# A change to a kernel

A Trainium2 kernel in raw Bass. Each change is traced through the code before it is run; then its result is given, and at the end why.

## The inputs

From the reference program:

~~~python
D_MODEL = 2048
BATCH = 1
SEQ = 256
DEPTH = 1
MIX_WIDTH = D_MODEL
DIFF_WIDTH = MIX_WIDTH // 2
SB_WIDTH = MIX_WIDTH - DIFF_WIDTH
DIFF_HEADS = 4
DIFF_QK_DIM = DIFF_WIDTH // (2 * DIFF_HEADS)
DIFF_V_DIM = 2 * DIFF_QK_DIM
SB_HEADS = 8
SB_HEAD_DIM = SB_WIDTH // SB_HEADS
D_FF = ((8 * D_MODEL // 3 + 255) // 256) * 256
ROPE_THETA = 500000.0
ROPE_DIM = DIFF_QK_DIM // 4
Q_BLOCK = 128
EPS = 1e-5
DIFF_QK_COLS = DIFF_HEADS * DIFF_QK_DIM
DIFF_V_COLS = DIFF_HEADS * DIFF_V_DIM
IN_COLS = 4 * DIFF_QK_COLS + DIFF_V_COLS + 3 * SB_WIDTH
kernel_name = "hybrid_diffattn_stickbreaking_macaron"
_drawn_inputs = setup_inputs
def setup_inputs(seed: int = 0) -> dict:
    key = jax.random.key(seed)
    ks = jax.random.split(key, 24)
    f32 = jnp.float32
    nrm = lambda k, shape, s: jax.random.normal(k, shape, f32) * s
    gain = lambda k, n: 1.0 + 0.01 * jax.random.normal(k, (DEPTH, n), f32)
    return {
        "x": jax.random.normal(ks[0], (BATCH, SEQ, D_MODEL), f32),
        "ffn1_norm": gain(ks[1], D_MODEL),
        "ffn1_w_gate": nrm(ks[2], (DEPTH, D_MODEL, D_FF), D_MODEL ** -0.5),
        "ffn1_w_up": nrm(ks[3], (DEPTH, D_MODEL, D_FF), D_MODEL ** -0.5),
        "ffn1_w_down": nrm(ks[4], (DEPTH, D_FF, D_MODEL), D_FF ** -0.5),
        "mix_norm": gain(ks[5], D_MODEL),
        "w_in": nrm(ks[6], (DEPTH, D_MODEL, IN_COLS), D_MODEL ** -0.5),
        "q_norm": gain(ks[7], DIFF_QK_DIM),
        "k_norm": gain(ks[8], DIFF_QK_DIM),
        "lambda_q1": nrm(ks[9], (DEPTH, DIFF_QK_DIM), 0.1),
        "lambda_k1": nrm(ks[10], (DEPTH, DIFF_QK_DIM), 0.1),
        "lambda_q2": nrm(ks[11], (DEPTH, DIFF_QK_DIM), 0.1),
        "lambda_k2": nrm(ks[12], (DEPTH, DIFF_QK_DIM), 0.1),
        "subln": gain(ks[13], DIFF_V_DIM),
        "w_out": nrm(ks[14], (DEPTH, MIX_WIDTH, D_MODEL), MIX_WIDTH ** -0.5),
        "ffn2_norm": gain(ks[15], D_MODEL),
        "ffn2_w_gate": nrm(ks[16], (DEPTH, D_MODEL, D_FF), D_MODEL ** -0.5),
        "ffn2_w_up": nrm(ks[17], (DEPTH, D_MODEL, D_FF), D_MODEL ** -0.5),
        "ffn2_w_down": nrm(ks[18], (DEPTH, D_FF, D_MODEL), D_FF ** -0.5),
        "final_norm": gain(ks[19], D_MODEL),
    }
def setup_inputs(seed=0):
    import zlib
    import numpy as np
    out = dict(_drawn_inputs(seed))
    spreads = {}
    factors = {'ffn1_norm': 8.0,
     'mix_norm': 5.838,
     'q_norm': 23.653,
     'k_norm': 23.969,
     'lambda_q1': 3.513,
     'subln': 64.0,
     'ffn2_norm': 44.51,
     'final_norm': 33.894,
     'lambda_q2': 6.841,
     'lambda_k2': 3.734}
    for name, (base, spread) in spreads.items():
        noise = np.random.default_rng([zlib.crc32(name.encode()), seed]).standard_normal(out[name].shape)
        drawn = base * np.exp(spread * noise) if base else spread * noise
        out[name] = __import__('jax').numpy.asarray(drawn.astype(out[name].dtype))
    for name, factor in factors.items():
        out[name] = (out[name] * factor).astype(out[name].dtype)
    return out
~~~

## The kernel

This version passes the check below. Parts that the changes do not touch are left out, as marked.

~~~python
from contextlib import ExitStack
import concourse.bass as bass
from concourse import mybir
F32 = mybir.dt.float32
F32R = mybir.dt.float32r
ALU = mybir.AluOpType
ACT = mybir.ActivationFunctionType
AX_X = mybir.AxisListType.X
P = 128
STRIP = 256
EPS = 1e-5
LAMBDA_INIT = 0.2
NEG = -1e30
# ... lines 14 to 20 left out
NORM_MIX, NORM_FFN2, NORM_FINAL = 1, 2, 3
def columns(table):
    at, out = 0, {}
# ... lines 24 to 27 left out
def hybrid_layer(nc, x_t, params, consts, ffn1_gate, ffn1_up, ffn1_down, w_in, w_out,
# ... lines 29 to 31 left out
    T = x_t.shape[2]
    KB = D // P
    NS = D // STRIP
# ... lines 35 to 37 left out
    phases = []
    s = g = r = 0
    ff_parts = []
    at = 0
# ... lines 42 to 61 left out
    for n, ph in enumerate(phases):
# ... lines 63 to 72 left out
    sb = lambda kind, p: (("sb_v", 4 + p, sb0 + 2 * (SBW // STRIP) + p) if kind == "v" else
                          ("sb_qk", 2 * p + (kind == "k"), sb0 + (kind == "k") * (SBW // STRIP) + p))
# ... lines 75 to 99 stand in the diff
        def sem(name):
            return ctx.enter_context(nc.semaphore(name))
        x_res = sbuf("x_res", [NS, 2, T])
        x_split = sbuf("x_split", [NS, 2, 2, T], F32R)
        h_split = sbuf("h_split", [NS, 2, 2, T], F32R)
# ... lines 105 to 107 left out
        strip_sum = sbuf("strip_sum", [2, 2, T])
        squares = sbuf("squares", [2, 2, T])
# ... lines 110 to 116 stand in the diff
        param_at, param_n = columns(PARAM_COLS)
        const_sb = sbuf("const_sb", [const_n])
        param_sb = sbuf("param_sb", [param_n])
# ... lines 120 to 127 stand in the diff
        lam_diff = sbuf("lam_diff", [1])
        neg_lam = sbuf("neg_lam", [1])
        warm = sbuf("warm", [2])
        qk = sbuf("qk", [4, 2, T])
        v = sbuf("v", [2, 2, STRIP])
# ... lines 133 to 147 stand in the diff
        first_squares = [qk[:, st, :, :] for st in range(4)] + [head_out[:, h, :, :] for h in range(2)] + \
                        [squares[:, h, :, :] for h in range(2)]
        psum = ctx.enter_context(nc.psum_tensor("psum", [P, 8, 512], F32))
# ... lines 151 to 167 left out
        psum_freed = sem("psum_freed")
# ... lines 169 to 180 left out
        norm_mean = sem("norm_mean")
        norm_power = sem("norm_power")
        norm_diag = sem("norm_diag")
        norm_spread_done = sem("norm_spread_done")
        norm_ready = sem("norm_ready")
        prepared = sem("prepared")
# ... lines 187 to 193 left out
        lam_exped = sem("lam_exped")
# ... lines 195 to 209 stand in the diff
        max_step = sem("max_step")
        exped = sem("exped")
        weight_step = sem("weight_step")
        first_map_scaled = sem("first_map_scaled")
# ... lines 214 to 227 stand in the diff
        sb_abs = sem("sb_abs")
        sb_z = sem("sb_z")
# ... lines 230 to 244 left out
        used_value = lambda c: USED_CREDIT + c + 1
# ... lines 246 to 256 stand in the diff
            a, b = int(first), n - int(last)
# ... lines 258 to 268 left out
        def both(ap):
            return ap.unsqueeze(1).broadcast_to([ap.shape[0], 2, ap.shape[1]])
# ... lines 271 to 314 left out
        def _(pool):
# ... lines 316 to 326 left out
            def power(out, in_, done):
                nc.gpsimd.tensor_tensor(out, in_, const("minus_half").broadcast_to(out.shape), ALU.pow).then_inc(done, 1)
            def norm_rstd(n):
                pool.wait_ge(norm_mean, n + 1)
# ... lines 331 to 365 stand in the diff
            norm_rstd(NORM_FINAL)
            pool.wait_ge(x_hi_made, 8 * NORM_FINAL + NS)
            pool.wait_ge(norm_ready, NORM_FINAL + 1)
# ... lines 369 to 372 left out
        def _(act):
# ... lines 374 to 489 left out
            def sb_hi_parts(p):
                act.wait_ge(sb_values_done, p + 1)
                nc.scalar.activation(h_split[:, 4 + p, :, 0, :], psum[:, 4:6, 0:256], ACT.Copy).then_inc(sb_hi, 1)
# ... lines 493 to 501 stand in the diff
                        nc.scalar.activation(lam_exp[:, :], psum[:, 4, 0:2], ACT.Exp).then_inc(lam_exped, 1)
# ... lines 503 to 512 left out
                def scale_first_map(p):
                    act.wait_ge(exped, 2 * p + 2)
                    act.wait_ge(weight_step, 3 * p + 1)
                    for h in range(2):
                        for b, (lo, hi) in enumerate(((0, 128), (128, 384))):
                            ins = nc.scalar.activation(prob[:, h, lo:hi], prob[:, h, lo:hi], ACT.Copy,
                                                       scale=inv_sum[:, h, b:b + 1])
                    ins.then_inc(first_map_scaled, 1)
# ... lines 521 to 535 stand in the diff
                    act.wait_ge(sb_scores_done, p + 1)
                    got = psum[:, 4:6, 0:384]
                    nc.scalar.activation(softplus, got, ACT.Abs, scale=SCALE).then_inc(sb_abs, 1)
                    nc.scalar.activation(z, got, ACT.Copy, scale=SCALE).then_inc(sb_z, 1)
                    act.wait_ge(sb_abs, p + 1)
                    nc.scalar.activation(softplus, softplus, ACT.Exp, scale=-1.0).then_inc(sb_log, 1)
# ... lines 542 to 546 left out
                for cc, kind, n in pe_steps:
                    if kind == "scores":
                        after[cc + 2].append((exps_1, n))
                        after[cc + 3].append((exps_2, n))
# ... lines 551 to 560 stand in the diff
                        after[cc].append((sb_exp, n))
                    if kind == "sb_values" and cc < 48:
                        after[cc].append((sb_hi_parts, n))
                for m, (kind, n, _) in enumerate(mix_strips):
                    s = ph["s0"] + m
                    for half in range(2):
                        cc = 2 * m + half
                        if half:
                            if kind in ("diff_qk", "sb_qk"):
                                copy_lo(s, m % 2, 1.0)
                            else:
                                act.wait_ge(chunk_used, used_value(2 * s + 1))
                                act.wait_ge(psum_freed, freed_value(s - 1))
                                act.wait_ge(norm_power, NORM_MIX + 1)
                                for b in range(2):
                                    ins = nc.scalar.activation(lo_sum[:, m % 2, b, :], psum[:, 2 * (m % 2) + b, 256:512],
                                                               ACT.Copy, scale=rstd_tok[:, b:b + 1])
# ... lines 578 to 587 stand in the diff
# ... lines 588 to 592 left out
        def _(dve):
# ... lines 594 to 625 left out
            def norm_means(n):
                dve.wait_ge(norm_done, n + 1)
                nc.vector.tensor_scalar(mean_sq[:, 0:2], psum[:, 4:6, 0], 1.0 / D, EPS, ALU.mult, ALU.add).then_inc(norm_mean, 1)
                if n != NORM_FINAL:
                    clear_sum()
            def norm_diagonal(n):
# ... lines 632 to 641 stand in the diff
                dve.wait_ge(norm_ready, n + 1)
            dve.wait_ge(params_landed, 16)
            lam = param("lambda").rearrange("p (a b) -> p a b", b=2)
            nc.vector.tensor_tensor(lam_in[:, :], lam[:, :, 0], lam[:, :, 1], ALU.mult).then_inc(lam_ready, 1)
            nc.vector.tensor_scalar(subln_gain[:, :], param("subln"), 1.0 - LAMBDA_INIT, None, ALU.mult)
            for st in range(NS):
# ... lines 648 to 653 left out
                cols = slice(2 * q * STRIP, 2 * (q + 1) * STRIP)
                nc.vector.tensor_tensor(w_split[:, c, 1, cols], w_raw[:, c, cols], w_split[:, c, 0, cols].bitcast(F32),
                                        ALU.subtract).then_inc(lo_made if q % 2 else even_lo, 1)
# ... lines 657 to 666 stand in the diff
                dve.wait_ge(lam_ready, 2)
                nc.vector.tensor_scalar(neg_lam[:, :], lam_diff[:, :], -LAMBDA_INIT, None, ALU.add).then_inc(lam_ready, 1)
# ... lines 669 to 740 left out
            def sb_lo_parts(p):
                dve.wait_ge(sb_hi, p + 1)
                nc.vector.tensor_tensor(h_split[:, 4 + p, :, 1, :], psum[:, 4:6, 0:256],
# ... lines 744 to 771 stand in the diff
                    stt(prob[:, :, :], psum[:, 4:8, 0:384], SCALE, mask, ALU.mult, ALU.add).then_inc(scored, 1)
                def maxima(p):
                    dve.wait_ge(scored, p + 1)
# ... lines 775 to 790 left out
                def weights(p):
                    dve.wait_ge(weight_step, 3 * p + 2)
                    dve.wait_ge(first_map_scaled, p + 1)
                    for h in range(2):
                        for b, (lo, hi) in enumerate(((0, 128), (128, 384))):
                            ins = stt(prob[:, h, lo:hi], prob[:, 2 + h, lo:hi], inv_sum[:, 2 + h, b:b + 1],
# ... lines 797 to 819 stand in the diff
# ... lines 820 to 828 left out
                def sb_exponent(p):
                    dve.wait_ge(sb_sums_done, p + 1)
                    nc.vector.tensor_tensor(sb_weight, z, psum[:, 6:8, 0:384], ALU.subtract).then_inc(sb_expo, 1)
                    dve.wait_ge(sb_expo, 2 * p + 1)
# ... lines 833 to 854 stand in the diff
                        after[cc].append((sb_exponent, n))
                    if kind == "sb_values" and cc < 48:
                        after[cc].append((sb_lo_parts, n))
                for cc, kind, n in pe_steps:
                    if kind == "scores":
                        after[cc].append((masked, n))
# ... lines 861 to 869 stand in the diff
                    for half in range(2):
                        cc = 2 * m + half
# ... lines 872 to 879 stand in the diff
                                    out = v[:, b, n % 2, :] if kind == "diff_v" else v[:, b, 0, :]
# ... lines 881 to 884 left out
                                ins.then_inc(psum_freed, 1)
# ... lines 886 to 901 stand in the diff
            dve.wait_ge(x_hi_made, 8 * NORM_FINAL + NS)
            for lo, hi in DVE_OUT:
                nc.vector.tensor_tensor(x_blocks[:, lo:hi, :], x_blocks[:, lo:hi, :],
                                        rstd[:, :].unsqueeze(1).broadcast_to([P, hi - lo, T]), ALU.mult).then_inc(out_ready, 1)
        @block.tensor
        def _(pe):
# ... lines 908 to 961 left out
            def x_strips(n, second):
                return lambda k: (x_ready, 8 * n + (HALF_K * second + k) // 2 + 1) if k % 2 == 0 else None
            def wait_banks(kind, n):
                for e in sorted(before[(kind, n)]):
                    pe.wait_ge(*bank_freed[e[0]](e[1]))
            def norm(n):
# ... lines 968 to 976 left out
                if n == NORM_FINAL:
                    for b in range(2):
                        pe.wait_ge(last_squared, b + 1)
# ... lines 980 to 996 stand in the diff
                    s = ph["s0"] + 2 * i
                    pe.wait_ge(psum_freed, s + 1)
# ... lines 999 to 1011 left out
            def residual(ph):
# ... lines 1013 to 1019 left out
                def body(i):
                    for j in range(2):
# ... lines 1022 to 1037 left out
                            merged_chunk(2 * s + 1, 2 * j + 1, j, kn, True, h_block(1), last_ready, last_block)
# ... lines 1039 to 1051 stand in the diff
                for c in range(4):
# ... lines 1053 to 1064 left out
            def weighted_values(out, v0, v1, weights):
                mm(out, v0, weights[:, 0:T], start=True, stop=False)
                return mm(out[:, P:T], v1, weights[:, T:384], start=False, stop=True)
            def values(p):
                pe.wait_ge(turn_copied, p + 1)
                pe.wait_ge(v_ready, 2 * p + 2)
# ... lines 1071 to 1089 stand in the diff
                for h in range(2):
                    q, k = qk[:, 0, h, :], qk[:, 1, h, :]
                    mm(psum[:, 4 + h, 0:T], k[:, 0:P], q, start=True, stop=True)
# ... lines 1093 to 1110 left out
            def lambda_sums(_):
                pe.wait_ge(lam_ready, 1)
# ... lines 1113 to 1121 stand in the diff
                    for half in range(2):
                        if half == 0:
# ... lines 1124 to 1130 stand in the diff
            for ph in phases:
# ... lines 1132 to 1137 stand in the diff
    import numpy as np
    key, tok = np.arange(P), np.arange(256)
    c = {"ones": np.ones((P, P)), "ident": np.eye(P), "tri": key[:, None] >= key[None, :]}
    diag = np.where(key[:, None] >= key[None, :], 0.0, NEG)
    c["causal"] = np.concatenate([diag, np.zeros((P, P)), diag], axis=1)
    after = key[None, :] > key[:, None]
# ... lines 1144 to 1157 left out
    blocks = width // P
    x_t = np.ascontiguousarray(np.asarray(x)[0].T.reshape(blocks, P, tokens).transpose(1, 0, 2))
    column = lambda a: np.asarray(a).reshape(-1, P).T
    swapped = lambda a: np.concatenate([np.asarray(a)[..., 16:32], np.asarray(a)[..., 0:16], np.asarray(a)[..., 32:]], axis=-1)
# ... lines 1162 to 1173 left out
    got = r.results[0]["out_t"]
    return np.ascontiguousarray(got.transpose(1, 0, 2).reshape(width, tokens).T)[None]
~~~

## The check

Each version is built for the chip and then run in the instruction-level simulator with its race detector on. The run must end, and the outputs must be finite and agree with the reference within bounds. A version can fail by a data race, a semaphore race, a deadlock, NaN or inf, wrong values, a read of memory that it has not written, or a refusal by the build. The simulator fills memory that was never written with NaN and refuses most reads of bytes that still belong to an earlier tile.

## Change 1, to the kernel above

~~~diff
--- before.py
+++ after.py
@@ -75,25 +75,28 @@
     for kind, p in (("q", 0), ("k", 0), ("v", 0), ("q", 1), ("k", 1), ("v", 1),
                     ("q", 2), ("k", 2), ("q", 3), ("k", 3), ("v", 2), ("v", 3)):
         mix_strips.append(sb(kind, p))
-    pe_steps = [(1, "norm", NORM_MIX), (2, "norm_spread", NORM_MIX), (3, "qk_norm", 0), (4, "qk_spread", 0)]
-    for n, m in enumerate((1, 2, 3, 6, 7, 8, 9), start=1):
-        pe_steps += [(2 * m + 2, "qk_norm", n), (2 * m + 3, "qk_spread", n)]
+    pe_steps = [(1, "norm", NORM_MIX), (2, "norm_spread", NORM_MIX)]
+    qk_strip = (0, 1, 2, 3, 6, 7, 8, 9)
+    for n, m in enumerate(qk_strip):
+        pe_steps.append((2 * m + 3, "qk_turn", n))
     pe_steps.append((11, "lambda", 0))
     for p in range(2):
         pe_steps += [(12 * p + 10, "scores", p), (12 * p + 15, "turn", p), (12 * p + 16, "values", p),
-                     (12 * p + 17, "out_norm", p), (12 * p + 18, "out_spread", p)]
+                     (12 * p + 18, "out_turn", p)]
     for p, (a, b, c) in enumerate(((29, 31, 33), (34, 36, 38), (40, 42, 46), (44, 46, 48))):
         pe_steps += [(a, "sb_scores", p), (b, "sb_sums", p), (c, "sb_values", p)]
-    rank = {"values": 0, "sb_values": 0, "qk_spread": 0, "out_spread": 0}
+    rank = {"values": 0, "sb_values": 0, "qk_turn": 0, "out_turn": 0}
     pe_steps.sort(key=lambda e: (e[0], rank.get(e[1], 1)))
-    banks = {"lambda": "X", "norm": "X", "norm_spread": "Y", "qk_norm": "X", "qk_spread": "Y", "scores": "XY",
-             "turn": "X", "values": "Y", "out_norm": "X", "out_spread": "Y", "sb_scores": "X", "sb_sums": "Y", "sb_values": "X"}
+    bank_sets = {"lambda": "4", "norm": "45", "norm_spread": "6", "scores": "4567", "turn": "45", "values": "67",
+                 "out_turn": "45", "sb_scores": "45", "sb_sums": "67", "sb_values": "45"}
+    qk_bank = lambda n: 6 if n % 2 == 0 else 4
+    banks_of = lambda step: str(qk_bank(step[1])) if step[0] == "qk_turn" else bank_sets[step[0]]
     order = [("norm", 0), ("norm_spread", 0)] + [e[1:] for e in pe_steps]
     order += [(kind, n) for n in (NORM_FFN2, NORM_FINAL) for kind in ("norm", "norm_spread")]
     before = {}
     for n, step in enumerate(order):
-        before[step] = {next(e for e in reversed(order[:n]) if b in banks[e[0]])
-                        for b in banks[step[0]] if any(b in banks[e[0]] for e in order[:n])}
+        before[step] = {next(e for e in reversed(order[:n]) if b in banks_of(e))
+                        for b in banks_of(step) if any(b in banks_of(e) for e in order[:n])}
     with ExitStack() as ctx:
         def sbuf(name, shape, dt=F32):
             return ctx.enter_context(nc.sbuf_tensor(name, [P, *shape], dt))
@@ -110,7 +113,7 @@
         silu_out = sbuf("silu_out", [2, T])
         square_sum = sbuf("square_sum", [2, T])
         mean_sq = sbuf("mean_sq", [4])
-        diag = sbuf("diag", [4, P])
+        diag = sbuf("diag", [2, P])
         rstd = sbuf("rstd", [T])
         rstd_tok = sbuf("rstd_tok", [2])
         const_at, const_n = columns(CONST_COLS)
@@ -120,8 +123,10 @@
         const = lambda name: const_sb[:, const_at[name][0]:const_at[name][1]]
         param = lambda name: param_sb[:, param_at[name][0]:param_at[name][1]]
         gain = param("gain").rearrange("p (n k) -> p n k", n=4)
-        cos_gain = sbuf("cos_gain", [2, T])
-        sin_gain = sbuf("sin_gain", [2, T])
+        rope_gain = sbuf("rope_gain", [2, 2, T])
+        rope_tok = sbuf("rope_tok", [2, 2, 2, 32])
+        rest_gain = sbuf("rest_gain", [2])
+        eps_mean = sbuf("eps_mean", [2, 2])
         subln_gain = sbuf("subln_gain", [2])
         lam_in = sbuf("lam_in", [2])
         lam_exp = sbuf("lam_exp", [2])
@@ -133,15 +138,20 @@
         prob = sbuf("prob", [4, 384])
         prob_t = sbuf("prob_t", [2, 384])
         head_out = sbuf("head_out", [2, 2, T])
-        roped = sbuf("roped", [2, 2, T])
-        partner = sbuf("partner", [2, T])
-        head_mean = sbuf("head_mean", [4])
-        head_rstd = sbuf("head_rstd", [4])
+        normed = sbuf("normed", [2, 2, T])
+        turned_cos = sbuf("turned_cos", [2, 2, 32])
+        turned_sin = sbuf("turned_sin", [2, 2, 32])
+        head_sq = sbuf("head_sq", [2, 4])
+        out_sq_sum = sbuf("out_sq_sum", [4])
+        head_mean = sbuf("head_mean", [2, 4])
+        head_rstd = sbuf("head_rstd", [2, 4])
+        out_mean_sq = sbuf("out_mean_sq", [4])
+        out_rstd = sbuf("out_rstd", [4])
         seg_max = sbuf("seg_max", [4, 3])
         neg_max = sbuf("neg_max", [4, 2])
         exp_sum = sbuf("exp_sum", [4, 2])
         inv_sum = sbuf("inv_sum", [4, 2])
-        out_sq = prob[:, 0:3, :].rearrange("p a b -> p (a b)")[:, 0:1024].rearrange("p (h d t) -> p h d t", h=2, d=2)
+        out_sq = prob[:, 0:3, :].rearrange("p a b -> p (a b)")[:, 0:1024].rearrange("p (h b d) -> p h b d", h=2, b=2)
         z = prob[:, 0:2, :]
         softplus = prob[:, 2:4, :]
         sb_weight = prob_t[:, :, :]
@@ -195,15 +205,15 @@
         mix_scaled = sem("mix_scaled")
         v_ready = sem("v_ready")
         qk_squared = sem("qk_squared")
-        qk_cosined = sem("qk_cosined")
-        qk_normed = sem("qk_normed")
+        rope_turned = sem("rope_turned")
+        rope_ready = sem("rope_ready")
+        eps_ready = sem("eps_ready")
         qk_mean_done = sem("qk_mean_done")
-        qk_partnered = sem("qk_partnered")
-        qk_sined = sem("qk_sined")
+        qk_products = sem("qk_products")
         qk_roped = sem("qk_roped")
         qk_power_done = sem("qk_power_done")
-        qk_diag = sem("qk_diag")
-        qk_spread_done = sem("qk_spread_done")
+        qk_normed = sem("qk_normed")
+        qk_turned = sem("qk_turned")
         qk_ready = sem("qk_ready")
         scores_done = sem("scores_done")
         scored = sem("scored")
@@ -214,14 +224,11 @@
         turned = sem("turned")
         turn_copied = sem("turn_copied")
         values_done = sem("values_done")
-        out_copied = sem("out_copied")
         out_squared = sem("out_squared")
-        out_summed = sem("out_summed")
         out_mean = sem("out_mean")
         out_power_done = sem("out_power_done")
-        out_diag = sem("out_diag")
-        out_spread_done = sem("out_spread_done")
         out_normed = sem("out_normed")
+        out_turned = sem("out_turned")
         out_hi = sem("out_hi")
         diff_ready = sem("diff_ready")
         sb_scores_done = sem("sb_scores_done")
@@ -246,11 +253,10 @@
         freed_value = lambda s: FREED_CREDIT + s + 1
         bank_freed = {
             "lambda": lambda n: (lam_exped, 1), "norm": lambda n: (norm_mean, n + 1),
-            "norm_spread": lambda n: (norm_ready, n + 1), "qk_spread": lambda n: (qk_ready, n + 1),
-            "out_spread": lambda n: (out_normed, n + 1),
-            "qk_norm": lambda n: (qk_mean_done, n + 1), "scores": lambda n: (scored, n + 1),
-            "turn": lambda n: (turn_copied, n + 1), "values": lambda n: (out_squared, n + 1),
-            "out_norm": lambda n: (out_mean, n + 1), "sb_scores": lambda n: (sb_z, n + 1),
+            "norm_spread": lambda n: (norm_ready, n + 1), "qk_turn": lambda n: (qk_ready, n + 1),
+            "out_turn": lambda n: (diff_ready, n + 1), "scores": lambda n: (scored, n + 1),
+            "turn": lambda n: (turn_copied, n + 1), "values": lambda n: (out_normed, n + 1),
+            "sb_scores": lambda n: (sb_z, n + 1),
             "sb_sums": lambda n: (sb_expo, 2 * n + 1), "sb_values": lambda n: (sb_ready, n + 1),
         }
         def loop(eng, n, body, first=False, last=False, unroll=1):
@@ -331,35 +337,16 @@
                 power(rstd_tok[:, :], mean_sq[:, 0:2], norm_power)
             norm_rstd(0)
             norm_rstd(NORM_MIX)
-            pool.wait_ge(prepared, 2)
-            def rotary(n):
-                pool.wait_ge(mix_scaled, n + 1)
-                if n > 1:
-                    pool.wait_ge(qk_ready, n - 1)
-                nc.gpsimd.tensor_tensor(roped[:, n % 2, :, :], strip_sum[:, n % 2, :, :], both(cos_gain[:, (n % 4) // 2, :]),
-                                        ALU.mult).then_inc(qk_cosined, 1)
-                pool.wait_ge(qk_partnered, n + 1)
-                nc.gpsimd.tensor_tensor(partner[0:32, :, :], partner[0:32, :, :], both(sin_gain[0:32, (n % 4) // 2, :]),
-                                        ALU.mult).then_inc(qk_sined, 1)
-                pool.wait_ge(qk_cosined, n + 1)
-                pool.wait_ge(qk_sined, n + 1)
-                nc.gpsimd.tensor_tensor(roped[0:32, n % 2, :, :], roped[0:32, n % 2, :, :], partner[0:32, :, :],
-                                        ALU.add).then_inc(qk_roped, 1)
             def qk_power(n):
                 pool.wait_ge(qk_mean_done, n + 1)
-                power(head_rstd[:, :], head_mean[:, :], qk_power_done)
+                power(head_rstd[:, n % 2, :], head_mean[:, n % 2, :], qk_power_done)
             def out_power(p):
                 pool.wait_ge(out_mean, p + 1)
-                power(head_rstd[:, :], head_mean[:, :], out_power_done)
-            for n in range(4):
-                rotary(n)
-                qk_power(n)
-            for n in range(4, 6):
-                rotary(n)
+                power(out_rstd[:, :], out_mean_sq[:, :], out_power_done)
+            for n in range(6):
                 qk_power(n)
             out_power(0)
             for n in range(6, 8):
-                rotary(n)
                 qk_power(n)
             out_power(1)
             norm_rstd(NORM_FFN2)
@@ -493,9 +480,19 @@
             def mix(ph):
                 after = {cc: [] for cc in range(48)}
                 def qk_square(n):
-                    act.wait_ge(mix_scaled, n + 1)
-                    nc.scalar.activation(squares[:, n % 2, :, :], strip_sum[:, n % 2, :, :],
-                                         ACT.Square).then_inc(qk_squared, 1)
+                    j = qk_strip[n] % 2
+                    act.wait_ge(psum_freed, freed_value(ph["s0"] + qk_strip[n]))
+                    for b in range(2):
+                        for h in range(2):
+                            cols = slice(h * P, (h + 1) * P)
+                            ins = nc.scalar.activation(squares[:, j, b, cols], strip_sum[:, j, b, cols], ACT.Square,
+                                                       accum_out=head_sq[:, n % 2, 2 * b + h:2 * b + h + 1])
+                    ins.then_inc(qk_squared, 1)
+                def qk_gain(n):
+                    act.wait_ge(qk_turned, n + 1)
+                    kind = (n % 4) // 2
+                    nc.scalar.activation(qk[:, n % 4, :, :], psum[:, qk_bank(n), :].rearrange("p (h t) -> p h t", h=2),
+                                         ACT.Copy, scale=rest_gain[:, kind:kind + 1]).then_inc(qk_ready, 1)
                 def exps(p, maps):
                     if (p, maps[0]) == (0, 0):
                         act.wait_ge(lam_ones, 1)
@@ -521,15 +518,18 @@
                 def turn_copy(p):
                     act.wait_ge(turned, p + 1)
                     nc.scalar.activation(prob_t[:, :, :], psum[:, 4:6, 0:384], ACT.Copy).then_inc(turn_copied, 1)
-                def out_copy(p):
+                def out_square(p):
                     act.wait_ge(values_done, p + 1)
-                    got = psum[:, 6:8, :].rearrange("p h (d t) -> p h d t", d=2)
-                    nc.scalar.activation(head_out[:, :, :, :], got, ACT.Copy).then_inc(out_copied, 1)
-                    nc.scalar.activation(out_sq, got, ACT.Square).then_inc(out_squared, 1)
+                    for h in range(2):
+                        for b in range(2):
+                            ins = nc.scalar.activation(out_sq[:, h, b, :], psum[:, 6 + h, b * T:(b + 1) * T], ACT.Square,
+                                                       accum_out=out_sq_sum[:, 2 * h + b:2 * h + b + 1])
+                    ins.then_inc(out_squared, 1)
                 def out_hi_parts(p):
-                    act.wait_ge(out_normed, p + 1)
+                    act.wait_ge(out_turned, p + 1)
+                    got = psum[:, 4:6, :].rearrange("p h (d t) -> p h d t", d=2)
                     for d in range(2):
-                        ins = nc.scalar.activation(h_split[:, 2 * p:2 * p + 2, d, 0, :], head_out[:, :, d, :], ACT.Copy,
+                        ins = nc.scalar.activation(h_split[:, 2 * p:2 * p + 2, d, 0, :], got[:, :, d, :], ACT.Copy,
                                                    scale=subln_gain[:, d:d + 1])
                     ins.then_inc(out_hi, 1)
                 def sb_logs(p):
@@ -551,10 +551,12 @@
                         after[cc + 4].append((scale_first_map, n))
                     if kind == "turn":
                         after[cc].append((turn_copy, n))
+                    if kind == "qk_turn":
+                        after[cc].append((qk_gain, n))
                     if kind == "values":
-                        after[cc].append((out_copy, n))
-                    if kind == "out_spread":
-                        after[cc + 1].append((out_hi_parts, n))
+                        after[cc].append((out_square, n))
+                    if kind == "out_turn":
+                        after[cc].append((out_hi_parts, n))
                     if kind == "sb_scores":
                         after[cc].append((sb_logs, n))
                     if kind == "sb_sums":
@@ -578,10 +580,8 @@
                                 ins.then_inc(lo_copied, 1)
                         c = 2 * ph["s0"] + cc + 2
                         hi_parts(c, c // 4, c % 4, HALF_K)
-                        if half and kind == "diff_qk" and m:
+                        if half and kind == "diff_qk":
                             qk_square(n)
-                        if cc == 2:
-                            qk_square(0)
                         for task, p in after[cc]:
                             task(p)
             for ph in phases:
@@ -632,10 +632,13 @@
                 if n == 0:
                     dve.wait_ge(norm_consts_landed, 16)
                 dve.wait_ge(norm_power, n + 1)
-                diagonal(2, rstd_tok[:, :], norm_diag)
-            def diagonal(blocks, values, done):
-                nc.vector.tensor_tensor(diag[:, 0:blocks, :], const("ident").unsqueeze(1).broadcast_to([P, blocks, P]),
-                                        values.unsqueeze(2).broadcast_to([P, blocks, P]), ALU.mult).then_inc(done, 1)
+                nc.vector.tensor_tensor(diag[:, :, :], const("ident").unsqueeze(1).broadcast_to([P, 2, P]),
+                                        rstd_tok[:, :].unsqueeze(2).broadcast_to([P, 2, P]), ALU.mult).then_inc(norm_diag, 1)
+            def eps_means():
+                dve.wait_ge(norm_mean, NORM_MIX + 1)
+                nc.vector.tensor_scalar(eps_mean[:, :, :], mean_sq[:, 0:2].unsqueeze(2).broadcast_to([P, 2, 2]), EPS, None,
+                                        ALU.mult).then_inc(eps_ready, 1)
+                dve.wait_ge(eps_ready, 1)
             def norm_copy(n):
                 dve.wait_ge(norm_spread_done, n + 1)
                 nc.vector.tensor_copy(rstd[:, :], psum[:, 6, 0:T]).then_inc(norm_ready, 1)
@@ -657,10 +660,18 @@
             def prepare():
                 dve.wait_ge(consts_landed, 16)
                 for n, name in enumerate(("q_norm", "k_norm")):
-                    nc.vector.tensor_scalar(cos_gain[:, n, :], const("cos"), param(name), None, ALU.mult)
                     swapped = param_at[("q_swapped", "k_swapped")[n]]
-                    nc.vector.tensor_scalar(sin_gain[0:32, n, :], const("sin")[0:32, :], param_sb[0:32, swapped[0]:swapped[1]],
+                    nc.vector.tensor_scalar(rope_gain[0:32, n, 0, :], const("cos")[0:32, :], param(name)[0:32, :], None, ALU.mult)
+                    nc.vector.tensor_scalar(rope_gain[0:32, n, 1, :], const("sin")[0:32, :], param_sb[0:32, swapped[0]:swapped[1]],
                                             None, ALU.mult).then_inc(prepared, 1)
+                    nc.vector.tensor_copy(rest_gain[:, n:n + 1], param(name))
+                dve.wait_ge(prepared, 2)
+                nc.vector.memset(rest_gain[0:32, :], 1.0).then_inc(prepared, 1)
+            def copy_rope():
+                dve.wait_ge(rope_turned, 1)
+                nc.vector.tensor_copy(rope_tok[:, :, :, :, :].rearrange("p n c b d -> p (n c b d)"),
+                                      psum[:, 6, 0:256]).then_inc(rope_ready, 1)
+                dve.wait_ge(rope_ready, 1)
             def finish_lambda():
                 dve.wait_ge(lam_exped, 1)
                 nc.vector.tensor_tensor(lam_diff[:, :], lam_exp[:, 1:2], lam_exp[:, 0:1], ALU.subtract).then_inc(lam_ready, 1)
@@ -744,28 +755,36 @@
                                         h_split[:, 4 + p, :, 0, :].bitcast(F32), ALU.subtract).then_inc(sb_ready, 1)
             def mix(ph):
                 after = {cc: [] for cc in range(50)}
-                def partners(n):
-                    dve.wait_ge(mix_scaled, n + 1)
-                    if n:
-                        dve.wait_ge(qk_roped, n)
-                    swap = [(i + 16) % 32 for i in range(32)]
-                    nc.vector.stream_shuffle(partner[0:32, :, :].rearrange("p h t -> p (h t)"),
-                                             strip_sum[0:32, n % 2, :, :].rearrange("p h t -> p (h t)"),
-                                             swap).then_inc(qk_partnered, 1)
+                def by_head(j):
+                    return strip_sum[:, j, :, :].rearrange("p b (h d) -> p b h d", h=2)
+                def qk_rope(n):
+                    j = qk_strip[n] % 2
+                    u = by_head(j)
+                    kind = (n % 4) // 2
+                    table = lambda c, d0, d1: rope_tok[:, kind, c, :, d0:d1].unsqueeze(2).broadcast_to([P, 2, 2, d1 - d0])
+                    dve.wait_ge(psum_freed, freed_value(ph["s0"] + qk_strip[n]))
+                    nc.vector.tensor_tensor(turned_cos[:, :, :, :], u[:, :, :, 0:32], table(0, 0, 32), ALU.mult)
+                    nc.vector.tensor_tensor(turned_sin[:, :, :, 0:16], u[:, :, :, 16:32], table(1, 0, 16), ALU.mult)
+                    nc.vector.tensor_tensor(turned_sin[:, :, :, 16:32], u[:, :, :, 0:16], table(1, 16, 32),
+                                            ALU.mult).then_inc(qk_products, 1)
                 def qk_means(n):
-                    dve.wait_ge(qk_normed, n + 1)
-                    nc.vector.tensor_scalar(head_mean[:, :], psum[:, 4, 0:4], 1.0 / P, EPS,
-                                            ALU.mult, ALU.add).then_inc(qk_mean_done, 1)
-                def qk_diagonal(n):
+                    dve.wait_ge(qk_squared, n + 1)
+                    stt(head_mean[:, n % 2, :].rearrange("p (b h) -> p b h", b=2),
+                        head_sq[:, n % 2, :].rearrange("p (b h) -> p b h", b=2), 1.0 / P, eps_mean[:, :, :],
+                        ALU.mult, ALU.add).then_inc(qk_mean_done, 1)
+                    j = qk_strip[n] % 2
+                    dve.wait_ge(qk_products, n + 1)
+                    nc.vector.tensor_tensor(by_head(j)[:, :, :, 0:32], turned_cos[:, :, :, :], turned_sin[:, :, :, :],
+                                            ALU.add).then_inc(qk_roped, 1)
+                def qk_normalize(n):
+                    j = qk_strip[n] % 2
                     dve.wait_ge(qk_power_done, n + 1)
-                    diagonal(4, head_rstd[:, :], qk_diag)
-                def spread_rstd():
-                    return psum[:, 6, :].rearrange("p (h t) -> p h t", h=2)
-                def qk_finish(n):
-                    dve.wait_ge(qk_spread_done, n + 1)
                     dve.wait_ge(qk_roped, n + 1)
-                    nc.vector.tensor_tensor(qk[:, n % 4, :, :], roped[:, n % 2, :, :], spread_rstd(),
-                                            ALU.mult).then_inc(qk_ready, 1)
+                    if n > 1:
+                        dve.wait_ge(qk_turned, n - 1)
+                    nc.vector.tensor_tensor(normed[:, n % 2, :, :].rearrange("p b (h d) -> p b h d", h=2), by_head(j),
+                                            head_rstd[:, n % 2, :].rearrange("p (b h) -> p b h", b=2).unsqueeze(3).broadcast_to(
+                                                [P, 2, 2, P]), ALU.mult).then_inc(qk_normed, 1)
                 def masked(p):
                     dve.wait_ge(scores_done, p + 1)
                     mask = const("causal").unsqueeze(1).broadcast_to([P, 4, 384])
@@ -797,23 +816,19 @@
                                       prob[:, h, lo:hi], ALU.mult, ALU.add)
                     ins.then_inc(weight_step, 1)
                 def out_means(p):
-                    dve.wait_ge(out_summed, p + 1)
-                    nc.vector.tensor_scalar(head_mean[:, :], psum[:, 4, 0:4], 1.0 / (2 * P), EPS, ALU.mult,
+                    dve.wait_ge(out_squared, p + 1)
+                    nc.vector.tensor_scalar(out_mean_sq[:, :], out_sq_sum[:, :], 1.0 / (2 * P), EPS, ALU.mult,
                                             ALU.add).then_inc(out_mean, 1)
-                def out_diagonal(p):
+                def out_normalize(p):
                     dve.wait_ge(out_power_done, p + 1)
-                    diagonal(4, head_rstd[:, :], out_diag)
-                def out_finish(p):
-                    dve.wait_ge(out_spread_done, p + 1)
-                    dve.wait_ge(out_copied, p + 1)
-                    for h in range(2):
-                        ins = nc.vector.tensor_tensor(head_out[:, h, :, :], head_out[:, h, :, :], both(psum[:, 6, h * T:(h + 1) * T]),
-                                                      ALU.mult)
-                    ins.then_inc(out_normed, 1)
+                    nc.vector.tensor_tensor(head_out[:, :, :, :], psum[:, 6:8, :].rearrange("p h (b d) -> p h b d", b=2),
+                                            out_rstd[:, :].rearrange("p (h b) -> p h b", h=2).unsqueeze(3).broadcast_to(
+                                                [P, 2, 2, T]), ALU.mult).then_inc(out_normed, 1)
                 def out_lo_parts(p):
                     dve.wait_ge(out_hi, p + 1)
+                    got = psum[:, 4:6, :].rearrange("p h (d t) -> p h d t", d=2)
                     for d in range(2):
-                        ins = stt(h_split[:, 2 * p:2 * p + 2, d, 1, :], head_out[:, :, d, :], subln_gain[:, d:d + 1],
+                        ins = stt(h_split[:, 2 * p:2 * p + 2, d, 1, :], got[:, :, d, :], subln_gain[:, d:d + 1],
                                   h_split[:, 2 * p:2 * p + 2, d, 0, :].bitcast(F32), ALU.mult, ALU.subtract)
                     ins.then_inc(diff_ready, 1)
                 def diagonals(ap):
@@ -833,22 +848,19 @@
                     nc.vector.tensor_tensor(diagonals(sb_weight), diagonals(sb_weight), on_diagonals("strict_neg"),
                                             ALU.add).then_inc(sb_expo, 1)
                 early = {cc: [] for cc in range(50)}
-                for cc, kind, n in sorted(pe_steps, key=lambda e: (e[0], e[1] != "out_spread", e[1] != "qk_norm")):
+                for cc, kind, n in pe_steps:
                     if kind == "norm":
                         early[cc].append((norm_means, n))
                         after[cc].append((norm_diagonal, n))
-                    if kind == "qk_norm":
-                        early[cc].append((qk_means, n))
-                        after[cc].append((qk_diagonal, n))
-                        after[cc - 1].insert(0, (partners, n))
-                    if kind == "qk_spread":
-                        after[cc].append((qk_finish, n))
-                    if kind == "out_norm":
-                        early[cc].append((out_means, n))
-                        after[cc].append((out_diagonal, n))
-                    if kind == "out_spread":
-                        after[cc].append((out_finish, n))
-                        after[cc + 2].append((out_lo_parts, n))
+                    if kind == "qk_turn":
+                        after[cc - 2].append((qk_rope, n))
+                        early[cc - 1].append((qk_means, n))
+                        after[cc - 1].append((qk_normalize, n))
+                    if kind == "values":
+                        early[cc + 1].append((out_means, n))
+                        after[cc + 1].append((out_normalize, n))
+                    if kind == "out_turn":
+                        after[cc + 1].append((out_lo_parts, n))
                     if kind == "sb_scores":
                         after[cc].append((sb_softplus, n))
                     if kind == "sb_sums":
@@ -861,9 +873,9 @@
                         after[cc + 1].append((maxima, n))
                         after[cc + 3].append((inverses, n))
                         after[cc + 4].append((weights, n))
-                def mix_scale(kind, n, j):
-                    out = strip_sum[:, j, :, :] if kind == "diff_qk" else qk[:, n % 2, :, :]
-                    nc.vector.tensor_tensor(out, strip_sum[:, j, :, :], both(rstd[:, :]), ALU.mult).then_inc(mix_scaled, 1)
+                def mix_scale(n, j):
+                    nc.vector.tensor_tensor(qk[:, n % 2, :, :], strip_sum[:, j, :, :], both(rstd[:, :]),
+                                            ALU.mult).then_inc(mix_scaled, 1)
                 for m, (kind, n, _) in enumerate(mix_strips):
                     s = ph["s0"] + m
                     j = m % 2
@@ -872,8 +884,8 @@
                         if half:
                             if kind in ("diff_qk", "sb_qk"):
                                 add_halves(s, j)
-                                if m:
-                                    mix_scale(kind, n, j)
+                                if kind == "sb_qk":
+                                    mix_scale(n, j)
                             else:
                                 dve.wait_ge(lo_copied, s + 1)
                                 for b in range(2):
@@ -886,16 +898,19 @@
                         c = 2 * ph["s0"] + cc + 2
                         for task, p in early[cc]:
                             task(p)
+                        if cc == 1:
+                            eps_means()
                         lo_parts(c, c % 4, HALF_K)
                         if cc == 2:
                             norm_copy(NORM_MIX)
-                            mix_scale("diff_qk", 0, 0)
                         for task, p in after[cc]:
                             task(p)
             for ph in phases:
                 {"ffn_in": ffn_in, "residual": residual, "mix": mix}[ph["kind"]](ph)
                 if ph is phases[1]:
                     prepare()
+                if ph is phases[3]:
+                    copy_rope()
             norm_means(NORM_FINAL)
             norm_diagonal(NORM_FINAL)
             norm_copy(NORM_FINAL)
@@ -980,17 +995,22 @@
                         for t in range(2):
                             ins = add(squares[:, 1, b, :], t, False, b == 1)
                 ins.then_inc(norm_done, 1)
-            def spread(kind, n, blocks, ready, done):
-                pe.wait_ge(ready, n + 1)
-                wait_banks(kind, n)
-                mm(psum[:, 6, 0:blocks * P], const("ones"), diag[:, 0:blocks, :].rearrange("p b t -> p (b t)"),
-                   start=True, stop=True).then_inc(done, 1)
             def norm_spread(n):
-                spread("norm_spread", n, 2, norm_diag, norm_spread_done)
-            def qk_spread(n):
-                spread("qk_spread", n, 4, qk_diag, qk_spread_done)
-            def out_spread(p):
-                spread("out_spread", p, 4, out_diag, out_spread_done)
+                pe.wait_ge(norm_diag, n + 1)
+                wait_banks("norm_spread", n)
+                mm(psum[:, 6, 0:T], const("ones"), diag[:, :, :].rearrange("p b t -> p (b t)"),
+                   start=True, stop=True).then_inc(norm_spread_done, 1)
+            def turn_rope():
+                pe.wait_ge(prepared, 3)
+                for e in sorted(before[("norm_spread", NORM_MIX)]):
+                    pe.wait_ge(*bank_freed[e[0]](e[1]))
+                for n in range(2):
+                    for c in range(2):
+                        for b in range(2):
+                            at = 128 * n + 64 * c + 32 * b
+                            ins = nc.tensor.transpose(psum[:, 6, at:at + 32], rope_gain[0:32, n, c, b * P:(b + 1) * P],
+                                                      const("ident")[0:32, 0:32])
+                ins.then_inc(rope_turned, 1)
             def ffn_in(ph):
                 n = ph["norm"]
                 def body(i):
@@ -1039,13 +1059,15 @@
                         else:
                             chunk(2 * s + 1, 2 * j + 1, j, kn, True, h_block(1), block_ready=last_ready)
                 loop(pe, ph["bodies"], body, first=ph["g0"] is None, last=ph["norm"] == NORM_FINAL, unroll=2)
-            def qk_norm(n):
-                pe.wait_ge(qk_squared, n + 1)
-                wait_banks("qk_norm", n)
-                for b in range(4):
-                    ins = mm(psum[:, 4, b:b + 1], squares[:, n % 2, b // 2, (b % 2) * P:(b % 2 + 1) * P],
-                             const("ones")[:, 0:1], start=True, stop=True)
-                ins.then_inc(qk_normed, 1)
+            def qk_turn(n):
+                pe.wait_ge(qk_normed, n + 1)
+                wait_banks("qk_turn", n)
+                for h in range(2):
+                    for b in range(2):
+                        at = h * T + b * P
+                        ins = nc.tensor.transpose(psum[:, qk_bank(n), at:at + P], normed[:, n % 2, b, h * P:(h + 1) * P],
+                                                  const("ident"))
+                ins.then_inc(qk_turned, 1)
             def scores(p):
                 pe.wait_ge(qk_ready, 4 * p + 4)
                 wait_banks("scores", p)
@@ -1071,19 +1093,20 @@
                 pe.wait_ge(psum_freed, freed_value(mix_s0 + 6 * p + 5))
                 wait_banks("values", p)
                 for h in range(2):
+                    mm(psum[:, 6 + h, 0:T], prob_t[:, h, 0:P], v[:, 0, h, :], start=True, stop=True)
+                    mm(psum[:, 6 + h, T:2 * T], prob_t[:, h, P:T], v[:, 0, h, :], start=True, stop=False)
+                    ins = mm(psum[:, 6 + h, T:2 * T], prob_t[:, h, T:384], v[:, 1, h, :], start=False, stop=True)
+                ins.then_inc(values_done, 1)
+            def out_turn(p):
+                pe.wait_ge(out_normed, p + 1)
+                wait_banks("out_turn", p)
+                for h in range(2):
                     for d in range(2):
-                        cols = slice(d * P, (d + 1) * P)
-                        ins = weighted_values(psum[:, 6 + h, d * T:(d + 1) * T], v[:, 0, h, cols], v[:, 1, h, cols],
-                                              prob_t[:, h, :])
-                ins.then_inc(values_done, 1)
-            def out_norm(p):
-                pe.wait_ge(out_squared, p + 1)
-                wait_banks("out_norm", p)
-                for b in range(4):
-                    for d in range(2):
-                        ins = mm(psum[:, 4, b:b + 1], out_sq[:, b // 2, d, (b % 2) * P:(b % 2 + 1) * P],
-                                 const("ones")[:, 0:1], start=d == 0, stop=d == 1)
-                ins.then_inc(out_summed, 1)
+                        for b in range(2):
+                            at = d * T + b * P
+                            ins = nc.tensor.transpose(psum[:, 4 + h, at:at + P], head_out[:, h, b, d * P:(d + 1) * P],
+                                                      const("ident"))
+                ins.then_inc(out_turned, 1)
             def sb_scores(p):
                 pe.wait_ge(mix_scaled, 8 + 2 * p + 2)
                 wait_banks("sb_scores", p)
@@ -1113,9 +1136,8 @@
                 wait_banks("lambda", 0)
                 mm(psum[:, 4, 0:2], const("ones"), lam_in[:, :], start=True, stop=True).then_inc(lam_ones, 1)
             mix_s0 = next(ph["s0"] for ph in phases if ph["kind"] == "mix")
-            steps = {"lambda": lambda_sums, "norm": norm, "norm_spread": norm_spread, "qk_norm": qk_norm, "qk_spread": qk_spread,
-                     "out_spread": out_spread, "scores": scores, "turn": turn, "values": values,
-                     "out_norm": out_norm, "sb_scores": sb_scores, "sb_sums": sb_sums, "sb_values": sb_values}
+            steps = {"lambda": lambda_sums, "norm": norm, "norm_spread": norm_spread, "qk_turn": qk_turn,
+                     "scores": scores, "turn": turn, "values": values, "out_turn": out_turn, "sb_scores": sb_scores, "sb_sums": sb_sums, "sb_values": sb_values}
             def mix(ph):
                 for m, (kind, _, _) in enumerate(mix_strips):
                     s = ph["s0"] + m
@@ -1124,7 +1146,7 @@
                             pe.wait_ge(psum_freed, s + 1)
                         c = 2 * s + half
                         chunk(c, c % 4, m % 2, HALF_K, half == 1, x_block(half),
-                              block_ready=x_strips(NORM_MIX, half) if m == 0 else None, still=kind in ("diff_v", "sb_v"))
+                              block_ready=x_strips(NORM_MIX, half) if m == 0 else None, still=kind != "sb_qk")
                         for cc, step, n in pe_steps:
                             if cc == 2 * m + half:
                                 steps[step](n)
@@ -1132,6 +1154,8 @@
                 {"ffn_in": ffn_in, "residual": residual, "mix": mix}[ph["kind"]](ph)
                 if ph is phases[1]:
                     pe.wait_ge(consts_landed, 16)
+                if ph is phases[2]:
+                    turn_rope()
             norm(NORM_FINAL)
             norm_spread(NORM_FINAL)
 def _constants():
~~~

### Trace

1. Inventory, in diff order.
- Scheduler tables: `qk_norm`, `qk_spread`, `out_norm` and `out_spread` become `qk_turn` (bank 6 or 4) and `out_turn` (banks 4, 5). `banks_of` replaces the X/Y sets.
- Buffers: `diag` is halved. `rope_gain`, `rope_tok`, `rest_gain`, `eps_mean`, `normed`, `turned_cos`, `turned_sin`, `head_sq`, `out_sq_sum`, `out_mean_sq` and `out_rstd` are new. `roped`, `partner`, `cos_gain` and `sin_gain` go.
- Semaphores: the `rope_*`, `eps_ready`, `qk_products`, `qk_turned` and `out_turned` family is new. `bank_freed` is rewritten.
- Pool: `rotary` goes, the powers stay.
- ACT: `qk_square` with accumulator, `qk_gain`, `out_square`, and `out_hi_parts` from PSUM.
- DVE: `eps_means`, `prepare`, `copy_rope`, `qk_rope`, `qk_means`, `qk_normalize`, the `out_*` steps, and `mix_scale` for `sb_qk` only.
- PE: `turn_rope`, `qk_turn`, `values`, `out_turn`, and `still=kind != "sb_qk"`.

2. Layout of the diff strips. With `still` true the output is token-major, [128 tokens of block b, 256 columns]. T and STRIP are both 256, so `strip_sum[:, j, b, :]` has the old shape. `by_head` splits columns into 2 heads of 128, which equals DIFF_QK_DIM = 1024/8. How `chunk` handles `block_ready` together with `still` for m = 0 is left out.

3. Rope table. `rope_gain[0:32, n, c, b*P:(b+1)*P]` is [32, 128]. With the 32x32 identity the transpose gives [128, 32] at column 128n + 64c + 32b, the last being 224 to 255. `copy_rope` flattens (n c b d) over `psum[:, 6, 0:256]`, the same order. The table terms are u[16:32] with rows 0:16 and u[0:16] with rows 16:32, which is the old shuffle by (i + 16) % 32.

4. Who frees bank 6 around the rope? `turn_rope` waits for `before[("norm_spread", NORM_MIX)]`, which is norm_spread 0, so `norm_ready` >= 1. The next writer, norm_spread(NORM_MIX), waits `norm_diag` >= 2. DVE issues that diagonal in the mix phase, after `copy_rope` has waited for its own `rope_ready`, provided the mix lies after `phases[3]`. The phase list is left out, though `ff_parts` suggests several parts.

5. `prepared` counts two from the loop and one from the memset, 3 in all, which matches PE's `pe.wait_ge(prepared, 3)`. Is the memset ordered after the copies into `rest_gain`? For n = 1 the increment rides on the sine product, and `tensor_copy(rest_gain[:, 1:2], ...)` is issued after it. `dve.wait_ge(prepared, 2)` therefore does not cover that copy. The memset overlaps it on partitions 0:32, write after write on one engine. The Trainium skill's VectorE page says the next op does not start until the pipe empties, but warns that this DRAIN is not a data-visibility fence, citing read-after-write cases. It does not settle write after write. This stays a possible race.

6. Arithmetic of the norm. The head norm of u·rstd equals u / sqrt(mean(u²) + EPS/rstd²), and rstd² = 1/mean_sq. `eps_mean = mean_sq * EPS` with index b broadcast over h is right. `head_sq` column 2b+h agrees with "(b h)". `eps_means` runs at cc = 1 after `norm_means` in `early[1]`, and waits `norm_mean` >= 2.

7. `strip_sum` hazards for strip m. `qk_rope` runs at after[2m+1] and reads. `qk_means` at early[2m+2] waits `qk_squared`, so ACT has finished reading before the in-place add, and it waits `qk_products` for the DVE products. `qk_normalize` waits `qk_roped`. The next writer of slot j comes at cc = 2m+5 at the earliest, later on the same queue. `normed` slot n%2 is rewritten only after `qk_turned` >= n-1, so turn n-2 is done.

8. Gain on ACT. `rest_gain` is 1.0 on rows 0:32, because the rope table already holds the gain there, and the param elsewhere. `qk_gain` waits `qk_turned`, and PE passed `prepared` >= 3 earlier, so the data is ordered behind the memset. The view "(h t)" of bank 6 or 4 matches `at = h * T + b * P`.

9. Out path. `values` gives [tokens, 256 features] per block: block 0 uses `prob_t[0:128]`, and block 1 accumulates two products. Four accumulator columns 2h+b feed `out_rstd` as "(h b)". `out_turn` waits `out_normed`, then transposes to d*T + b*P. Banks 4 and 5 are freed by `diff_ready`, incremented by the last reader, `out_lo_parts`.

10. Removed blocks and the waits that counted them. Formerly `mix_scale` ran for every diff_qk strip (m = 0 at cc == 2, the others through `if m`) and for every sb_qk strip. That is 8 + 8 = 16 increments of `mix_scaled`. Now the only call is under `if kind == "sb_qk": mix_scale(n, j)`, which gives 8 increments over the four q and four k strips. The three other printed users, in `rotary`, `partners` and `qk_square`, are gone.

11. Which wait remains? PE's `sb_scores` keeps `pe.wait_ge(mix_scaled, 8 + 2 * p + 2)` as a context line. For p = 0 it needs 10; for p = 3 it needs 16. Could the v strips add the missing ones? The old p = 3 value 16 equals exactly 8 + 8, and the old diff waits n + 1 were contiguous for n = 4 and later across the two diff_v strips at m = 4, 5. The printed v branch ends in `psum_freed`. So no v increment fits the old arithmetic, and no printed line gives `mix_scaled` a starting credit.

12. Trip by trip. The sb strips start at m = 12. At cc = 29 PE reaches `sb_scores` 0, when strips 12 and 13 have raised `mix_scaled` to 2. PE holds at 10. Even if DVE ran every later strip the total would be 8. DVE needs PE's later chunks for those strips, and `sb_softplus` needs ACT, which waits `sb_scores_done` >= 1. Nothing raises the semaphore, so PE stops for ever.

13. Space: `diag` loses 1 KiB, `partner` 2 KiB and `roped` is traded for `normed`; the small buffers added are under 2 KiB. No growth.

14. Weighing. The stranded wait is certain on every schedule: 10 is required and at most 8 can arrive. The `rest_gain` overlap in step 5 comes earlier in time, but depends on whether same-queue overwrites count as a race. The forecast is a hang at the first `sb_scores`.

Verdict before the run: it deadlocks (chance of passing: 3 in 100).

### Result

The version failed with a data race.

~~~text
RaceCondition: Single-core race (core 0)
WRITE(rest_gain) without proper synchronization with prior op WRITE(rest_gain) which is DVE instruction #196, but this WRITE is only synchronized with DVE instructions through #195.
Prior Instruction I-2944 : DVE TensorCopy out=[dt.float32@rest_gain_set+1:[[2, 128], [1, 1]]] in=[dt.float32@param_sb_set+65:[[74, 128], [1, 1]]] 
Current Instruction I-2946 : DVE Memset wait:S[prepared]>=2 out=[dt.float32@rest_gain_set:[[2, 32], [1, 2]]] mode=Const constant=1065353216  update:S[prepared]++1
~~~

## Trying a fix

Step 5 found it: the prior write I-2944, DVE #196, is the `rest_gain` copy for n = 1; `prepared` at 2 reaches only #195, the sine product, so Memset I-2946 is unordered. The increment belongs on the copy. The count stranded in steps 10 to 12 is mended too.

~~~diff
--- before.py
+++ after.py
@@ -664,6 +664,6 @@
                     nc.vector.tensor_scalar(rope_gain[0:32, n, 0, :], const("cos")[0:32, :], param(name)[0:32, :], None, ALU.mult)
                     nc.vector.tensor_scalar(rope_gain[0:32, n, 1, :], const("sin")[0:32, :], param_sb[0:32, swapped[0]:swapped[1]],
-                                            None, ALU.mult).then_inc(prepared, 1)
-                    nc.vector.tensor_copy(rest_gain[:, n:n + 1], param(name))
+                                            None, ALU.mult)
+                    nc.vector.tensor_copy(rest_gain[:, n:n + 1], param(name)).then_inc(prepared, 1)
                 dve.wait_ge(prepared, 2)
                 nc.vector.memset(rest_gain[0:32, :], 1.0).then_inc(prepared, 1)
@@ -1109,5 +1109,5 @@
                 ins.then_inc(out_turned, 1)
             def sb_scores(p):
-                pe.wait_ge(mix_scaled, 8 + 2 * p + 2)
+                pe.wait_ge(mix_scaled, 2 * p + 2)
                 wait_banks("sb_scores", p)
                 for h in range(2):
~~~

With the increment on each copy, `prepared` at 2 covers both copies and all products before them, and the total stays 3 for PE. `sb_scores` now waits for 2, 4, 6 and 8, and `mix_scale` supplies 8. No space is added. The remaining risk is a fault that the early race hid, likely around left-out lines such as `chunk` with `still`, or the earlier reuse of `squares`; a pass is more likely than not. Chance of passing: 70 in 100.

The patched version failed with a data race.

~~~text
RaceCondition: Single-core race (core 0)
WRITE(prob) without proper synchronization with prior op WRITE(prob) which is Activation instruction #588, but this WRITE is only synchronized with Activation instructions through #582.
Prior Instruction I-1833 : ACT Activation out=[dt.float32@prob_set+768:[[1536, 128], [1, 256]], dt.float32@out_sq_sum_set+3:[[4, 128], [1, 1]]] in=[dt.float32@psum_set+3840:[[4096, 128], [1, 256]], 0, 1, 0] func=ActivationFunctionType.Square  update:S[out_squared]++1
Current Instruction I-1844 : ACT Activation wait:S[sb_scores_done]>=1 out=[dt.float32@prob_set+768:[[1536, 128], [1, 768]]] in=[dt.float32@psum_set+2048:[[4096, 128], [512, 2], [1, 384]], 0, 0.08838834764831845, 0] func=ActivationFunctionType.Abs  update:S[sb_abs]++1
~~~

### A second try, on top of the first

The first `rest_gain` fault is gone; a race that it hid shows. I-1833, Activation #588, is the last Square of `out_square(1)`, writing `out_sq` columns 768 to 1023 of `prob` after chunk 28. I-1844 is the Abs of `sb_logs(0)`, writing `softplus` from column 768 after chunk 29; its wait on `sb_scores_done` covers Activation only through #582. The change set this off by removing `out_norm`: PE waited there on `out_squared` before it issued `sb_scores` 0, so that semaphore carried the order. Now PE's bank wait for `sb_scores` 0 goes back only to `turn` 1. The Abs must wait for `out_squared` at 2, its full total. That also covers the overlap of `z` with the other Squares. A wait in `sb_logs` covers both writes directly. After `out_square(0)`, `masked(1)` already has DVE's wait in `out_means(0)`.

~~~diff
--- before.py
+++ after.py
@@ -534,4 +534,5 @@
                     ins.then_inc(out_hi, 1)
                 def sb_logs(p):
+                    act.wait_ge(out_squared, 2)
                     act.wait_ge(sb_scores_done, p + 1)
                     got = psum[:, 4:6, 0:384]
~~~

The increment on #588 follows the three earlier Squares of its step, so all four precede the writes of `softplus` and `z`. ACT issues `out_square(1)` before `sb_logs(0)`, and both increments of `out_squared` arrive without help from later steps, so the wait cannot strand ACT. No space or count changes. What remains is a later hidden race, likely where a removed PE wait also ordered something in left-out lines; a pass is likelier than a failure. Chance of passing: 77 in 100.

The patched version passed the check.

The pass clears both races in the simulator; the patched version was not run on a chip. It cures them and keeps the whole change. The run before the pass had met `sb_scores_done` >= 1, so PE was past the mended count for p = 0, but the old count's hang was never run and no hunk was tested alone. The first Abs gives up its freedom to start before the last Square completes; for later p that wait is already met. The printed code shows no further place to mend.

## Why change 1 failed

The deciding rule comes from the messages: an overlapping write on the same queue, DVE's or ACT's, still needs a wait or an explicit drain that covers the earlier write. ACT came under it as DVE did: for ACT's own earlier writes, a wait on another engine's semaphore counts only as far back as that engine had itself waited.

Before the change, `prepare()` wrote only `cos_gain` and `sin_gain`, with no overlapping writes.

Harm on a chip is unclear for the gain. The Trainium skill's VectorE page describes a DRAIN between ops, yet denies that it makes read-after-write safe; the pair here is write after write. If the copy landed last, rows 0 to 31 of the k gain would hold the parameter instead of 1.0, and the gain would apply twice (not run).

The trace in hindsight. Step 5 found the exact pair, but left it as "a possible race", and step 14 ranked it behind the hang. The assumption was that the checker might excuse overlapping writes on one queue. No schedule makes that wait cover the copy, and the memset runs long before `sb_scores`.

The hang of steps 10 to 12 is sound by count, but it was never run: the race stopped the first check, and both tries carried the mended count `2 * p + 2`.

No step looked at the writes of `sb_logs`, where the second race showed. Step 9 followed `out_square` into `out_rstd` but did not ask which later writer of `prob` had relied on the wait in the removed `out_norm`.

Step 13's small buffers total 2184 bytes, not under 2 KiB. Against 3072 bytes removed, its "No growth" still holds.

To carry over. When a write is followed by a second overlapping write on the same queue, other than PE's, check that the increment behind the wait sits on the last earlier write to those bytes, on a compute instruction after it, or on an instruction of another engine that is itself ordered after it. On such a queue, rank a wait that falls short in program order, where no other wait and no drain reaches the earlier write, as certain for this checker, and place it by when it is executed. When a step is removed, ask which later writers leaned on the waits it held.
